# A change to a kernel

A Trainium2 kernel in raw Bass. Each change is traced through the code before it is run; then its result is given, and at the end why.

## The inputs

From the reference program:

~~~python
D_MODEL = 1024
BATCH = 1
SEQ = 512
DEPTH = 2
CHUNK = 64
RMS_EPS = 1e-6
DN_WIDTH = D_MODEL // 2
DN_DHEAD = 128
DN_HEADS = DN_WIDTH // DN_DHEAD
DN_CONV = 4
SA_WIDTH = D_MODEL // 4
SA_DHEAD = 64
SA_HEADS = SA_WIDTH // SA_DHEAD
SA_DKV = SA_DHEAD
IDX_HEADS = 4
IDX_DHEAD = 64
IDX_TOPK_MAX = 256
Q_BLOCK = 128
HG_WIDTH = D_MODEL // 4
HG_DHEAD = 64
HG_HEADS = HG_WIDTH // HG_DHEAD
D_MIX = DN_WIDTH + SA_WIDTH + HG_WIDTH
D_FF = 2816
FFN_CONV = 3
SPLIT_SIZES = (DN_WIDTH, DN_WIDTH, DN_WIDTH, DN_WIDTH, DN_HEADS, DN_HEADS,
               SA_WIDTH, SA_DKV, SA_DKV, IDX_HEADS * IDX_DHEAD, IDX_DHEAD, IDX_HEADS,
               HG_WIDTH, HG_WIDTH, HG_WIDTH, HG_WIDTH)
D_IN = sum(SPLIT_SIZES)
SPLIT_POINTS = tuple(int(p) for p in np.cumsum(SPLIT_SIZES)[:-1])
HEAD_DIM = 64
LRU_WIDTH = D_MODEL // 2
LRU_BLOCKS = LRU_WIDTH // HEAD_DIM
SB_HEADS = D_MODEL // 256
FOX_HEADS = D_MODEL // 256
SB_WIDTH = SB_HEADS * HEAD_DIM
CONV_WIDTH = 4
LRU_C = 8.0
def setup_inputs(seed=0):
    out = dict(first_inputs(seed))
    for name, value in second_inputs(seed + 1).items():
        if name != "x":
            out[name + "_2"] = value
    return out
def setup_inputs(seed=0):
    import zlib
    import numpy as np
    out = dict(_drawn_inputs(seed))
    spreads = {}
    factors = {'hg_lb': 7.337,
     'hg_norm': 2.996,
     'b_fgate_2': 34.216,
     'conv_b_2': 2.889,
     'b_rgate_2': 57.214,
     'b_igate_2': 32.888,
     'g_qk_2': 3.513}
    for name, (base, spread) in spreads.items():
        noise = np.random.default_rng([zlib.crc32(name.encode()), seed]).standard_normal(out[name].shape)
        drawn = base * np.exp(spread * noise) if base else spread * noise
        out[name] = __import__('jax').numpy.asarray(drawn.astype(out[name].dtype))
    for name, factor in factors.items():
        out[name] = (out[name] * factor).astype(out[name].dtype)
    return out
~~~

## The kernel

This version passes the check below. Parts that the changes do not touch are left out, as marked.

~~~python
from contextlib import ExitStack, contextmanager
import concourse.bass as bass
from concourse import mybir
F32 = mybir.dt.float32
F32R = mybir.dt.float32r
I32 = mybir.dt.int32
ALU = mybir.AluOpType
ACT = mybir.ActivationFunctionType
AX = mybir.AxisListType.X
P = 128
T = 512
NT = T // P
D = 1024
KD = D // P
DEPTH = 2
C = 64
NC = T // C
F = 2816
NF = F // P
# ... lines 20 to 33 left out
FFN_SLOTS = 2 * NF
# ... lines 35 to 43 stand in the diff
DN_RING = 7
# ... lines 45 to 63 left out
        self.sem = ctx.enter_context(nc.semaphore(name))
        self.name = name
        self.seen = {}
    def restart(self, key):
        self.seen[key] = [0, 0]
    def next(self, eng, n=1):
        at = self.seen.setdefault(id(eng), [0, 0])
        at[1] += n
        eng.wait_ge(self.sem, at[0] + at[1])
    def ring(self, eng, depth):
        at = self.seen.setdefault(id(eng), [0, 0])
        at[1] += 1
        if isinstance(at[0], int) and at[0] + at[1] <= depth:
            return
        eng.wait_ge(self.sem, at[0] + (at[1] - depth))
# ... lines 79 to 85 left out
def loop(eng, times, per):
    base = {}
    for e in per:
        at = e.seen.setdefault(id(eng), [0, 0])
        base[e] = at[0] + at[1]
    with eng.Fori(0, times) as i:
        for e, n in per.items():
            e.seen[id(eng)] = [i * n + base[e], 0]
        yield i
        for e, n in per.items():
            assert e.seen[id(eng)][1] == n, (e.name, e.seen[id(eng)][1], n)
    for e, n in per.items():
        e.seen[id(eng)] = [base[e] + times * n, 0]
def program(nc, a, out):
    ctx = ExitStack()
    with ctx:
        def sb(name, *shape, dt=F32):
            return ctx.enter_context(nc.sbuf_tensor(name, list(shape), dt))
        def ev(name):
            return Event(nc, ctx, name)
        ps = ctx.enter_context(nc.psum_tensor("ps", [P, 8, 512], F32))
        xT = sb("xT", P, KD, T)
        at_h = (nc.sbuf_base + 31) // 32 * 32
        hT = sb("hT", P, KD, T)
        hh = nc.alloc_sbuf_tensor_at("hh", [P, KD, T], F32R, offset=at_h)
        wring = sb("wring", P, 2, 2, 8, P)
        sq = sb("sq", P, 4, T)
# ... lines 113 to 116 left out
        ones = sb("ones", P, 512)
# ... lines 118 to 125 left out
        reset = sb("reset", P, T)
        hsel = sb("hsel", P, 4, P)
# ... lines 128 to 133 stand in the diff
        tiny = sb("tiny", 4, 2, 8)
        head = sb("head", 4, 8)
# ... lines 136 to 138 left out
        cact = sb("cact", P, 8)
# ... lines 140 to 143 left out
        AN = 30720
# ... lines 145 to 148 left out
        ah = rounded("ah", 0, NF * T)
        al = rounded("al", NF * T, NF * T)
        hl = rounded("hl", AN - 2 * KD * T, KD, T)
        wh = rounded("wh", AN - KD * T, 2, 8, P)
        wl = rounded("wl", AN - KD * T // 2, 2, 8, P)
# ... lines 154 to 171 left out
        saq = take(2, T)
# ... lines 173 to 175 left out
        sav = take(NT, 64)
# ... lines 177 to 193 left out
        sak_of = [sak, oT[:, 3, :]]
# ... lines 195 to 260 left out
        w_hi = ev("w_hi")
        w_lo = ev("w_lo")
        h_sum = ev("h_sum")
# ... lines 264 to 271 stand in the diff
        p_loaded = ev("p_loaded")
# ... lines 273 to 286 left out
        pool_order = ev("pool_order")
        par_ready = ev("par_ready")
        mm_done = ev("mm_done")
        mm_free = ev("mm_free")
        bc_done = ev("bc_done")
        bc_used = ev("bc_used")
        sq_ready = ev("sq_ready")
        sq_used = ev("sq_used")
        std_done = ev("std_done")
        rec_done = ev("rec_done")
        h_ready = ev("h_ready")
        y_ready = ev("y_ready")
        x_ready = ev("x_ready")
# ... lines 300 to 306 left out
        act_ready = ev("act_ready")
        down_done = ev("down_done")
        ix_go = ev("ix_go")
# ... lines 310 to 350 left out
        hg_turn = ev("hg_turn")
        hg_turned = ev("hg_turned")
        hg_ds = ev("hg_ds")
        hg_s = ev("hg_s")
        hg_o = ev("hg_o")
# ... lines 356 to 362 stand in the diff
        lr_sig = ev("lr_sig")
# ... lines 364 to 378 left out
        ff_sel = ev("ff_sel")
# ... lines 380 to 393 stand in the diff
        ada = a["w_ada_2"].rearrange("l (k p) f -> l p k f", p=P)
# ... lines 395 to 402 left out
        block = ctx.enter_context(nc.Block())
        @block.sync
        def _(sp):
            place = [0, 0]
            def begin(turns):
                place[:] = [turns, 0]
            def slot(halves, i=None):
                p = place[1] % 2
                turn = place[0] + place[1] // 2
                if i is not None:
                    turn = turn + i
                sp.wait_ge(w_free[p].sem, turn + 1)
# ... lines 415 to 421 stand in the diff
                return lambda p: [(wring[:, p, 0, :, 0:n], src[:, :, c0:c0 + n]),
                                  (wring[:, p, 1, :, 0:n], src[:, :, c1:c1 + n])]
            def ffn(up, down):
                with sp.Fori(0, NF // 2) as i:
                    for j in range(2):
                        slot(lambda p: [(wring[:, p, h, :, :],
# ... lines 428 to 439 stand in the diff
                         x_in.rearrange("b (n p) d -> p (b n) d", p=P)).then_inc(x_loaded.sem, 16)
            sp.wait_ge(rows_clear.sem, 1)
            def rows(dst, src):
                sp.dma_start(dst, src).then_inc(p_loaded.sem, 16)
            for l in range(DEPTH):
                A, B = prow[:, 0, l, 0, :], prow[:, 0, l, 1, :]
# ... lines 446 to 455 left out
                A, B = prow[:, 1, l, 0, :], prow[:, 1, l, 1, :]
# ... lines 457 to 469 left out
            with sp.Fori(0, DEPTH) as l:
# ... lines 471 to 480 left out
                for c in (HGQ, HGF, HGG, HGI):
                    slot(cols(w, c, c + P))
                wo = at_layer(wo1, l)
# ... lines 484 to 490 stand in the diff
                ffn(up[0], dn[0])
# ... lines 492 to 498 left out
            sp.wait_ge(out_cp.sem, 2 * NT)
# ... lines 500 to 503 left out
        def _(g):
# ... lines 505 to 540 left out
            def turn(n):
                g.wait_ge(layer_end.sem, n)
                g.sem_inc(tick.sem, 1)
                g.wait_ge(tick.sem, 1)
# ... lines 545 to 586 stand in the diff
                        src = a[key][bass.ds(l, 1)].rearrange("l (j e) i o -> e i (l j) o", e=2)[o]
                        g.dma_start(wg[64 * o:64 * o + 64, n, :, 64 * o:64 * o + 64], src)\
# ... lines 589 to 598 left out
                g.sem_inc(pad_ready.sem, 1)
                g.wait_ge(ff_sel.sem, 1)
                for h in range(4):
                    b = BIAS[h % 2]
# ... lines 603 to 608 stand in the diff
            link = Order(s, act_order)
            n_sq = [0]
            n_norm = [0]
            place = [0, 0, 0]
            n_split = [0]
            def begin(turns):
                for x in scoped:
                    x.restart(id(s))
                mm_done.seen[id(s)][1] = 1
                n_sq[0] = n_norm[0] = 0
                place[:] = [turns, 0, 0]
                n_split[0] = 0
            def split(i=None, whole=False, first=None):
                p, half = place[1] % 2, place[2]
                if half == 0:
                    turn = place[0] + place[1] // 2
                    s.wait_ge(w_loaded[p].sem, (turn + 1 if i is None else turn + i + 1) * 48)
                mm_done.ring(s, 2)
                if first:
                    first()
                s.activation(wh[:, n_split[0] % 2, :, :], wring[:, p, half, :, :], ACT.Copy).then_inc(w_hi.sem, 1)
                n_split[0] += 1
                place[1] += 1 if half or whole else 0
                place[2] = 0 if half or whole else 1
            def parts(shift=None):
                for k in range(KD):
                    h_sum.next(s)
                    if shift is None:
                        s.activation(hh[:, k, :], sq[:, k % 4, :], ACT.Copy).then_inc(h_hi.sem, 1)
                    else:
                        s.activation(hh[:, k, :], sq[:, k % 4, :], ACT.Identity, bias=shift(k))\
                            .then_inc(h_hi.sem, 1)
# ... lines 641 to 654 stand in the diff
                n_norm[0] += 1
                R, N = (NT * len(srcs), P) if rows else (P, T)
                s.activation(std[0:R, 0:N], ps[0:R, 7, 0:N], ACT.Sqrt, bias=epsc[0:R, 0:1], scale=1.0 / n)\
                    .then_inc(std_done.sem, 1)
# ... lines 659 to 679 left out
# ... lines 680 to 686 stand in the diff
                        act_ready.ring(s, 2) if h == 0 else None
                        s.activation(conv[:, h, j, :], ps[:, 2 * j + h, :], ACT.Copy, scale=up_weight(i, j, h))\
                            .then_inc(act_tap.sem, 1)
                    elif h == 0:
                        act_ready.ring(s, 2)
                        s.activation(conv[:, 0, j, :], ps[:, 2 * j, :], func).then_inc(act_gelu.sem, 1)
                def gate(j):
                    if conv_first:
                        act_in.next(s)
                        s.activation(conv[:, 0, j, :], conv[:, 0, j, :], func).then_inc(act_gelu.sem, 1)
                def pairs(i, turn, last=False):
                    for j in range(2):
                        split(turn, first=lambda: tap(i, j, 0), whole=last and j == 1)
                        gate(j)
                        split(turn, first=lambda: tap(i, j, 1), whole=last and j == 1)
                split()
                per = {mm_done: 4, act_ready: 2}
                if conv_first:
                    per[act_in] = 2
                pairs(0, None)
                with loop(s, NF // 2 - 2, per) as i:
# ... lines 708 to 717 stand in the diff
# ... lines 718 to 720 left out
            s.activation(cact[:, :], cs[:, :], ACT.Silu).then_inc(c_act.sem, 1)
            end(1)
            with s.Fori(0, DEPTH) as l:
# ... lines 724 to 797 left out
                place[1] += OUT_SLOTS
                mm_done.seen[id(s)][1] += KD
# ... lines 800 to 820 stand in the diff
# ... lines 821 to 882 left out
        def _(pe):
            place = [0, 0]
            n_split = [0]
            n_mm = [0]
            n_sq = [0]
            n_norm = [0]
            def begin(turns):
# ... lines 890 to 896 stand in the diff
                pe.wait_ge(layer_go.sem, go)
            def loaded(i=None):
                p = place[1] % 2
                turn = place[0] + place[1] // 2
                pe.wait_ge(w_loaded[p].sem, (turn + 1 if i is None else turn + i + 1) * 48)
# ... lines 902 to 907 left out
            def product(dst, w, h, wlo, hlo, first=True, last=True):
                pe.matmul(dst, w, h, start=first, stop=False)
                pe.matmul(dst, w, hlo, start=False, stop=False)
                return pe.matmul(dst, wlo, h, start=False, stop=last)
            def bank():
                mm_free.next(pe)
                b = n_mm[0] % 4
                n_mm[0] += 1
                return b
# ... lines 917 to 925 left out
            def token_tile(N):
# ... lines 927 to 931 left out
                m.then_inc(mm_done.sem, 1)
            def out_pair(src):
                p = loaded()
                for half in range(2):
                    b = bank()
                    for k in range(KD):
                        m = pe.matmul(ps[:, b, :], wring[:, p, half, k, :], src[:, k, :],
# ... lines 939 to 953 stand in the diff
                    sq_ready.next(pe)
                    if m == 0 and n_norm[0]:
                        pe.wait_ge(std_done.sem, n_norm[0])
# ... lines 957 to 960 left out
                    i.then_inc(sq_used.sem, 1)
# ... lines 962 to 971 left out
            def attention(q, k, v, second=False, beside=None):
# ... lines 973 to 998 left out
                for i in range(19):
# ... lines 1000 to 1003 left out
                    if beside:
# ... lines 1005 to 1049 stand in the diff
            pe.wait_ge(const_ready.sem, 1)
            pe.wait_ge(p_loaded.sem, 16 * DEPTH * PARAM_LOADS)
# ... lines 1052 to 1063 left out
            with pe.Fori(0, DEPTH) as l:
# ... lines 1065 to 1073 left out
                def index(i):
                    t, h = 1 + i // 4, i % 4
                    if i == 0:
                        ix_go.next(pe)
                    if i >= 2:
                        pe.wait_ge(ix_relu.sem, i - 1)
                    r, K = 64 * (h % 2), (t + 1) * P
                    pe.matmul(ps[:, 4 + 2 * (h % 2), 0:K], saqi[r:r + 64, h // 2, t * P:(t + 1) * P],
# ... lines 1082 to 1089 stand in the diff
                token_tile(P)
# ... lines 1091 to 1098 stand in the diff
                    for o, src in enumerate((gg, bet)):
                        m = pe.matmul(ps[:, 6, 8 * n + 4 * o:8 * n + 4 * o + 4], src[0:4, n * P:(n + 1) * P],
# ... lines 1101 to 1104 left out
                def ring(*key):
                    n = DN_AT[key]
                    if n >= DN_RING:
                        pe.wait_ge(dn_v.sem, n - DN_RING + 1)
                    return dn_bank(*key)
# ... lines 1110 to 1121 left out
                def block(x, h):
                    return lambda n: x[:, h, n, :]
# ... lines 1124 to 1143 left out
                for h in HEADS:
                    dn_r.next(pe)
                    turn(ring("RT", h), block(Rm, h))
                for i in range(1, 6):
# ... lines 1148 to 1155 stand in the diff
                        if i < 5:
                            four(ring("YT", i, h), block(Rm, h), block(Xm, h))
# ... lines 1158 to 1192 left out
                pe.wait_ge(rc_oc.sem, NC)
# ... lines 1194 to 1201 stand in the diff
                            if g_ >= 4:
# ... lines 1203 to 1224 left out
                for q in range(2):
# ... lines 1226 to 1233 left out
                    m.then_inc(hg_o.sem, 1)
                norm(1, bdones[:])
                norm(1, bdones[:])
                mix_ready.next(pe)
                for n in range(4):
# ... lines 1239 to 1252 stand in the diff
                norm(1, bdones[:])
                norm(1, bdones[:])
# ... lines 1255 to 1306 left out
                pe.wait_ge(std_done.sem, n_norm[0])
# ... lines 1308 to 1310 left out
                norm(2)
                mix_ready.next(pe)
# ... lines 1313 to 1319 stand in the diff
                    pe.wait_ge(out_cp.sem, n - 3)
                for k in range(4):
                    m = pe.transpose(ps[:, n % 4, k * P:(k + 1) * P],
                                     xT[:, 4 * (n % 2) + k, (n // 2) * P:(n // 2 + 1) * P], ident[:])
                m.then_inc(out_tr.sem, 1)
        @block.vector
        def _(v):
            link = Order(v, dve_order)
            def begin():
# ... lines 1329 to 1335 stand in the diff
                v.drain().then_inc(layer_end.sem, 1)
# ... lines 1337 to 1342 stand in the diff
                w = n_split[0] % 2
                n_split[0] += 1
                w_hi.next(v)
                v.tensor_tensor(wl[:, w, :, :], wring[:, p, h, :, :], wh[:, w, :, :].bitcast(F32), ALU.subtract)\
                    .then_inc(w_lo.sem, 1)
                if h or whole:
                    v.drain().then_inc(w_free[p].sem, 1)
                    half[:] = [1 - p, 0]
                else:
                    half[1] = 1
# ... lines 1353 to 1406 left out
            def softmax(lgb, prb, mxb, smb, mask, dst):
# ... lines 1408 to 1427 left out
                for i in range(20):
                    if i < 16:
                        top(i)
                    if 1 <= i < 17:
# ... lines 1432 to 1438 stand in the diff
                def later(i, j, h):
                    act_tap.next(v)
                    b, dst = filled(), conv[:, h, j, :]
# ... lines 1442 to 1446 left out
                def parted(i, j):
                    k = bass.ds(i * (2 * T) + j * T, T)
                    link(v.tensor_copy(ah[:, k], conv[:, 0, j, :]))
                    v.tensor_tensor(al[:, k], conv[:, 0, j, :], ah[:, k].bitcast(F32), ALU.subtract)\
                        .then_inc(act_ready.sem, 1)
                def product(i, j):
                    act_gelu.next(v)
                    link(v.tensor_tensor(conv[:, 0, j, :], conv[:, 0, j, :], conv[:, 1, j, :], ALU.mult))
                    parted(i, j)
                def pairs(i, before=None, last=False):
                    for j in range(2):
# ... lines 1458 to 1490 stand in the diff
                src = ps[:, 4 + n % 4, 0:P] if n < 4 else ps[:, 4 + n % 4, P:2 * P]
                v.tensor_copy(pall[:, n // 4, (n // 2) % 2, n % 2, :], src).then_inc(pt_copied.sem, 1)
# ... lines 1493 to 1499 left out
            for k in range(KD):
                v.wait_ge(xt_done.sem, k + 1)
                v.tensor_copy(xT[:, k, :], ps[:, k % 4, :]).then_inc(xt_copied.sem, 1)
            v.wait_ge(c_act.sem, 1)
# ... lines 1504 to 1509 left out
            v.tensor_tensor(lbs[:, 0, :], hgw[:, 4:6], hgw[:, 4:6], ALU.subtract)
            v.tensor_tensor(lbs[:, 1, :], hgw[:, 14:16], hgw[:, 4:6], ALU.subtract)
            end(1)
            with v.Fori(0, DEPTH) as l:
                begin()
                v.tensor_copy(par[:, :, :], pall[:, 0, bass.ds(l, 1), :, :].rearrange("p o a b -> p (o a) b"))
                v.tensor_copy(lb[:, 0, :], lbs[:, bass.ds(l, 1), :].rearrange("p o a -> p (o a)"))
                v.tensor_copy(head[:, 0:3], tiny[:, bass.ds(l, 1), 0:3].rearrange("p o a -> p (o a)"))
                v.drain()
# ... lines 1519 to 1586 left out
                for n, dst in enumerate([zT[:, j, :] for j in range(4)] + [hgq[:, j, :] for j in range(2)] + \
# ... lines 1588 to 1592 left out
                    v.sem_inc(conv_done.sem, 1)
                    pick(4)
                for j in range(2):
# ... lines 1596 to 1598 left out
# ... lines 1599 to 1607 stand in the diff
                        oT[:, 4:6, :])
                v.sem_inc(g_in.sem, 1)
# ... lines 1610 to 1795 left out
                for c in range(1, NC):
                    for q in range(2):
                        for e in range(2):
                            r, at_ = slice(64 * e, 64 * e + 64), ((c - 1) // 2) * P + q * 64
# ... lines 1800 to 1803 left out
                v.drain().then_inc(hg_s.sem, 1)
                for q in range(2):
                    hg_o.next(v)
                    v.tensor_copy(ho[:, q, :], ps[:, 4 + q, :]).then_inc(hg_oc.sem, 1)
                hg_oc.next(v, 2)
                for q in range(2):
                    root()
# ... lines 1811 to 1818 stand in the diff
                    v.tensor_copy(hT[:, k, :], ps[:, b, :])
                    free()
                    v.sem_inc(y_ready.sem, 1)
# ... lines 1822 to 1838 stand in the diff
                v.drain().then_inc(par_ready.sem, 1)
                link(v.tensor_tensor(modP[:, :], mods[:, bass.ds(l, 1), :].rearrange("p o a -> p (o a)"),
# ... lines 1841 to 1852 left out
                def mod_norm(j):
# ... lines 1854 to 1867 stand in the diff
# ... lines 1868 to 1880 left out
                def fx_norm(j):
                    dst, src = fxq if j < 2 else fxk, fxraw[:, j, :]
# ... lines 1883 to 1988 left out
                v.sem_inc(mix_ready.sem, 1)
                for k in range(KD):
# ... lines 1991 to 1993 left out
# ... lines 1994 to 2003 stand in the diff
# ... lines 2004 to 2025 left out
~~~

## The check

Each version is built for the chip and then run in the instruction-level simulator with its race detector on. The run must end, and the outputs must be finite and agree with the reference within bounds. A version can fail by a data race, a semaphore race, a deadlock, NaN or inf, wrong values, a read of memory that it has not written, or a refusal by the build. The simulator fills memory that was never written with NaN and refuses most reads of bytes that still belong to an earlier tile.

## Change 1, to the kernel above

~~~diff
--- before.py
+++ after.py
@@ -35,9 +35,10 @@
 SLOTS_1 = 16 + OUT_SLOTS + FFN_SLOTS
 SLOTS_2 = 10 + OUT_SLOTS + 2 * FFN_SLOTS
 ADA = 9 * D
-ADA_W = 512
-NA = ADA // ADA_W
-NA_PROJ = 8
+ADA_W = 384
+NA = ADA // ADA_W // 2
+AJ = ADA_W // P
+DOWN_END = [(NF * (d + 1) - 1) // KD for d in range(KD)]
 PARAM_LOADS = 25
 BIAS = (64, 0)
 HEADS = range(4)
@@ -128,6 +129,7 @@
         epsc = sb("epsc", P, 1)
         wada = sb("wada", P, 2, ADA_W)
         ada_sum = sb("ada_sum", P, ADA_W)
+        ada_out = sb("ada_out", P, ADA_W)
         mods = sb("mods", P, 2, ADA // P)
         pall = sb("pall", P, 2, 2, 2, P)
         par = sb("par", P, 2, P)
@@ -264,8 +266,7 @@
         h_hi = ev("h_hi")
         small_hi = ev("small_hi")
         ada_loaded = [ev("ada_loaded0"), ev("ada_loaded1")]
-        ada_open = ev("ada_open")
-        ada_ready = ev("ada_ready")
+        ada_step = ev("ada_step")
         ada_used = ev("ada_used")
         small_lo = ev("small_lo")
         x_loaded = ev("x_loaded")
@@ -356,7 +357,6 @@
         hg_oc = ev("hg_oc")
         mix_ready = ev("mix_ready")
         c_act = ev("c_act")
-        mod_done = ev("mod_done")
         fx_raw = ev("fx_raw")
         g_gelu = ev("g_gelu")
         lr_gates = ev("lr_gates")
@@ -380,14 +380,14 @@
         pad_ready = ev("pad_ready")
         small2_copied = ev("small2_copied")
         small_loaded = ev("small_loaded")
-        scoped = [bc_done, bc_used, ix_go, ada_ready, ada_used, w_hi, w_lo, h_sum, h_hi, small_hi, small_lo,
+        scoped = [bc_done, bc_used, ix_go, *ada_loaded, ada_step, ada_used, w_hi, w_lo, h_sum, h_hi, small_hi, small_lo,
                   dve_order, act_order, pool_order, par_ready, mm_done, mm_free, sq_ready, sq_used, std_done,
                   rec_done, h_ready, y_ready, x_ready, small_done, small_copied, conv_done, silu_done,
                   act_in, act_tap, act_gelu, act_ready, down_done, ix_done, ix_relu, ix_used, lg_done, lg_max, at_exp,
                   at_norm, at_turn, at_copied, at_pv, at_out, g_in, g_abs, g_soft, g_cum, g_turn, g_cols,
                   g_ecol, dn_q, dn_p, dn_v, dn_exp, dn_r, rc_ws, rc_u, rc_o, rc_ds, rc_s, rc_oc,
                   hg_sig, hg_f, hg_ln, hg_b, hg_sub, hg_exp, hg_qk, hg_gram, hg_pred, hg_dec, hg_edec, hg_kd,
-                  hg_turn, hg_turned, hg_ds, hg_s, hg_o, hg_oc, mix_ready, c_act, mod_done, fx_raw, g_gelu,
+                  hg_turn, hg_turned, hg_ds, hg_s, hg_o, hg_oc, mix_ready, c_act, fx_raw, g_gelu,
                   lr_gates, lr_sig, lr_tanh, lr_b, lr_y, sb_z, sb_sp, sb_l, sb_p, sb_min, sb_exp, sb_w,
                   sb_pv, sb_out, sb_used, ff_in, ff_ln, ff_sel, pad_ready, small2_copied]
         x_in = a["x"]
@@ -415,7 +415,7 @@
                 sp.sem_inc(slot_open.sem, 1)
                 for dst, src in halves(p):
                     sp.dma_start(dst, src).then_inc(w_loaded[p].sem, 16)
-                if len(halves(p)) == 2:
+                for n in range(3 - len(halves(p))):
                     sp.sem_inc(w_loaded[p].sem, 16)
                 place[1] += 1
             def cols(src, c0, c1, n=P):
@@ -428,12 +428,17 @@
                                          up[:, :, bass.ds(i * (2 * P) + (j * P + h * F), P)])
                                         for h in range(2)], i)
                 place[1] += NF - 2
-                with sp.Fori(0, NF // 2) as i:
-                    for j in range(2):
-                        slot(lambda p: [(wring[:, p, 0, 4 * h:4 * h + 4, :].rearrange("p a b -> p (a b)"),
-                                         down[bass.ds(i * (2 * P) + j * P, P), h * 512:(h + 1) * 512])
-                                        for h in range(2)], i)
-                place[1] += NF - 2
+                rows_ = down.rearrange("(k p) d -> p k d", p=P)
+                for n in range(NF):
+                    runs = []
+                    for f in range(KD * n, KD * n + KD):
+                        d, k = f // NF, f % NF
+                        if runs and runs[-1][0] == d:
+                            runs[-1][2] += 1
+                        else:
+                            runs.append([d, k, 1, f % KD])
+                    slot(lambda p: [(wring[:, p, 0, j:j + m, :], rows_[:, k:k + m, d * P:(d + 1) * P])
+                                    for d, k, m, j in runs])
             def at_layer(src, l):
                 return src[bass.ds(l, 1)].rearrange("l p k f -> (l p) k f")
             sp.dma_start(arena[:, 0:NT * D].rearrange("p (n d) -> p n d", n=NT),
@@ -484,7 +489,7 @@
                 for c in range(0, D, 2 * P):
                     slot(cols(wo, c, c + P))
                 ffn(at_layer(up1, l), dn1[bass.ds(l, 1)].rearrange("l f d -> (l f) d"))
-            with sp.Fori(0, DEPTH) as l:
+            for l in range(DEPTH):
                 begin(l * (SLOTS_2 // 2) + DEPTH * SLOTS_1 // 2)
                 up = [up2[bass.ds(l, 1), j].rearrange("l p k f -> (l p) k f") for j in range(2)]
                 dn = [dn2[bass.ds(l, 1), j].rearrange("l f d -> (l f) d") for j in range(2)]
@@ -545,42 +550,23 @@
                 for s in scoped:
                     g.sem_clear(s.sem)
                 g.sem_inc(layer_go.sem, 1)
-            def modulation(l):
-                src = ada[bass.ds(l, 1)].rearrange("l p k f -> (l p) k f")
-                def load(k, col):
-                    g.dma_start(wada[:, k % 2, :], src[:, k, col]).then_inc(ada_loaded[k % 2].sem, 16)
-                def block(i, last=False):
-                    steps = [i * (2 * KD - 1)]
-                    def link(ins):
-                        ins.then_inc(pool_order.sem, 1)
-                        steps[0] = steps[0] + 1
-                        g.wait_ge(pool_order.sem, steps[0])
-                    for k in range(KD):
-                        if k < KD - 1:
-                            load(k + 1, bass.ds(i * ADA_W, ADA_W))
-                        elif not last:
-                            load(0, bass.ds(i * ADA_W + ADA_W, ADA_W))
-                        w, c_ = wada[:, k % 2, :], cact[:, k:k + 1].broadcast_to([P, ADA_W])
-                        if k == 0:
-                            g.wait_ge(ada_used.sem, i + 1)
-                            g.sem_inc(ada_open.sem, 1)
-                        g.wait_ge(ada_loaded[k % 2].sem, l * (8 * NA * KD) + i * (8 * KD) + 16 * (k // 2 + 1))
-                        link(g.tensor_tensor(w if k else ada_sum[:, :], w, c_, ALU.mult))
-                        if k:
-                            link(g.tensor_tensor(ada_sum[:, :], ada_sum[:, :], w, ALU.add))
-                    g.sem_inc(ada_ready.sem, 1)
-                g.sem_inc(ada_used.sem, 1)
-                load(0, slice(0, ADA_W))
-                with g.Fori(0, NA - 1) as i:
-                    block(i)
-                block(NA - 1, last=True)
+            def conditioning(src, col, first):
+                for n in range(NA * KD):
+                    i, m = first + n, n % KD
+                    if i >= 2:
+                        g.wait_ge(ada_step.sem, i - 1)
+                    at_ = n // KD * ADA_W
+                    g.dma_start(wada[:, i % 2, :], src[:, m, bass.ds(col + at_, ADA_W)])\
+                        .then_inc(ada_loaded[i % 2].sem, 16)
             turn(3)
             with g.Fori(0, DEPTH) as l:
-                modulation(l)
+                conditioning(ada[0], l * (ADA // 2), 0)
                 turn(l * 3 + 6)
-            with g.Fori(0, DEPTH) as l:
+            for l in range(DEPTH):
                 g.dma_start(wsm[:, :, :], w2[bass.ds(l, 1)].rearrange("l p k f -> (l p) k f")[:, :, FXF:FXF + 4])\
                     .then_inc(small_loaded.sem, 16)
+                if l + 1 < DEPTH:
+                    conditioning(ada[l + 1], 0, 0)
                 for n, key in enumerate(("w_rgate_2", "w_igate_2")):
                     for o in range(2):
                         g.wait_ge(h_ready.sem, 16)
@@ -603,6 +589,8 @@
                     g.dma_start(fxq[b:b + 1, h, :], fF[h:h + 1, :]).then_inc(small_loaded.sem, 16)
                     g.dma_start(fxk[b + 32:b + 33, h, :], fneg[h:h + 1, :]).then_inc(small_loaded.sem, 16)
                 g.wait_ge(small_loaded.sem, l * 208 + 208)
+                if l + 1 < DEPTH:
+                    conditioning(ada[l + 1], ADA // 2, NA * KD)
                 turn(l * 3 + 12)
         @block.scalar
         def _(s):
@@ -641,14 +629,16 @@
             def end(go):
                 s.drain().then_inc(layer_end.sem, 1)
                 s.wait_ge(layer_go.sem, go)
+            def square(src):
+                if n_sq[0] >= 4:
+                    s.wait_ge(sq_used.sem, n_sq[0] - 3)
+                s.activation(sq[:, n_sq[0] % 4, :], src, ACT.Square).then_inc(sq_ready.sem, 1)
+                n_sq[0] += 1
             def norm(srcs, n, before=None, rows=False):
                 for k, src in enumerate(srcs):
                     if before:
                         before(k)
-                    if n_sq[0] >= 4:
-                        s.wait_ge(sq_used.sem, n_sq[0] - 3)
-                    s.activation(sq[:, n_sq[0] % 4, :], src, ACT.Square).then_inc(sq_ready.sem, 1)
-                    n_sq[0] += 1
+                    square(src)
                 s.wait_ge(sq_used.sem, n_sq[0])
                 if n_norm[0]:
                     s.wait_ge(rec_done.sem, n_norm[0])
@@ -680,7 +670,7 @@
             def up_weight(i, j, h):
                 at_ = P + B_TAP + h * NF + j
                 return par[:, :, :].rearrange("p a b -> p (a b)")[:, bass.ds(i * 2 + at_, 1)]
-            def ffn(func, conv_first):
+            def ffn(func, conv_first, after=None):
                 s.preload_act_table(func)
                 def tap(i, j, h):
                     if conv_first:
@@ -708,10 +698,11 @@
                     pairs(i + 1, i)
                 place[1] += NF - 4 - 2
                 pairs(NF // 2 - 1, None, True)
-                with loop(s, NF // 2 - 1, {mm_done: 2}) as i:
-                    split(i, whole=True)
-                    split(i, whole=True)
-                place[1] += NF - 2 - 2
+                for n in range(NF):
+                    if n + 2 < NF:
+                        split(whole=True)
+                    if after and n in DOWN_END:
+                        after(DOWN_END.index(n))
             def gates_softplus(dst, tmp, bias):
                 link(s.activation(tmp[0:4, :], dst[0:4, :], ACT.Abs))
                 link(s.activation(tmp[0:4, :], tmp[0:4, :], ACT.Exp, scale=-1.0))
@@ -800,21 +791,26 @@
                 split()
                 norm([xT[:, k, :] for k in range(KD)], D, lambda k: x_ready.next(s))
                 parts()
-                ffn(ACT.Gelu_apprx_tanh, True)
-                tiles = [7, 0, 1, 2, 3, 4, 5, 6]
-                norm([hT[:, k, :] for k in tiles], D, lambda k: y_ready.next(s))
+                def down_square(d):
+                    y_ready.next(s)
+                    square(hT[:, d, :])
+                ffn(ACT.Gelu_apprx_tanh, True, down_square)
+                norm([], D)
                 end(l + 2)
-            with s.Fori(0, DEPTH) as l:
+            for l in range(DEPTH):
                 begin(l * (SLOTS_2 // 2) + DEPTH * SLOTS_1 // 2)
                 split()
                 par_ready.next(s)
                 norm([xT[:, k, :] for k in range(KD)], D)
                 parts(lambda k: modP[:, k:k + 1])
-                ffn(ACT.Silu, False)
+                def down_square(d):
+                    x_ready.next(s)
+                    square(xT[:, d, :])
+                ffn(ACT.Silu, False, down_square)
+                norm([], D)
+                split()
                 s.wait_ge(small_loaded.sem, l * 208 + 16)
                 s.activation(wsh[:, :, :], wsm[:, :, :], ACT.Copy).then_inc(small_hi.sem, 1)
-                norm([xT[:, k, :] for k in range(KD)], D, lambda k: x_ready.next(s))
-                split()
                 parts(lambda k: modP[:, 24 + k:25 + k])
                 for j in range(7):
                     split()
@@ -890,7 +886,7 @@
                 for x in scoped:
                     x.restart(id(pe))
                 place[:] = [turns, 0]
-                n_split[0] = n_mm[0] = n_sq[0] = n_norm[0] = n_mod[0] = 0
+                n_split[0] = n_mm[0] = n_sq[0] = n_norm[0] = 0
                 pe.sem_inc(mm_done.sem, 1)
             def end(go):
                 pe.drain().then_inc(layer_end.sem, 1)
@@ -939,15 +935,18 @@
                                       start=k == 0, stop=k == KD - 1)
                     m.then_inc(mm_done.sem, 1)
                 pe.drain().then_inc(w_free[p].sem, 1)
+            def norm_part(k, n, lhsT=None):
+                sq_ready.next(pe)
+                if k == 0 and n_norm[0]:
+                    pe.wait_ge(std_done.sem, n_norm[0])
+                pe.matmul(ps[:, 7, :], ones[:, 0:P] if lhsT is None else lhsT, sq[:, n_sq[0] % 4, :],
+                          start=k == 0, stop=k == n - 1).then_inc(sq_used.sem, 1)
+                n_sq[0] += 1
+                if k == n - 1:
+                    n_norm[0] += 1
             def norm(n, lhsT=None):
                 for k in range(n):
-                    sq_ready.next(pe)
-                    if k == 0 and n_norm[0]:
-                        pe.wait_ge(std_done.sem, n_norm[0])
-                    pe.matmul(ps[:, 7, :], ones[:, 0:P] if lhsT is None else lhsT, sq[:, n_sq[0] % 4, :],
-                              start=k == 0, stop=k == n - 1).then_inc(sq_used.sem, 1)
-                    n_sq[0] += 1
-                n_norm[0] += 1
+                    norm_part(k, n, lhsT)
             def row_norms(n):
                 R = NT * n
                 for m in range(n):
@@ -1005,45 +1004,50 @@
                         beside(i)
                     if i >= 3:
                         weighted(i - 3)
-            n_mod = [0]
-            def modulate(b, n=1):
-                for i in range(n_mod[0], n_mod[0] + n):
-                    ada_ready.next(pe)
-                    for j in range(ADA_W // P):
-                        m = pe.matmul(ps[:, b, i * (ADA_W // P) + j:i * (ADA_W // P) + j + 1],
-                                      ada_sum[:, j * P:(j + 1) * P], ones[:, 0:1], start=True, stop=True)
-                    m.then_inc(ada_used.sem, 1)
-                n_mod[0] += n
-                if n_mod[0] in (NA_PROJ, NA):
-                    pe.drain().then_inc(mod_done.sem, 1)
-            def ffn():
+            def conditioned(n):
+                ada_step.next(pe, KD)
+                for j in range(AJ):
+                    m = pe.matmul(ps[:, 5, bass.ds(n * AJ + j, 1)], ada_out[:, j * P:(j + 1) * P], ones[:, 0:1],
+                                  start=True, stop=True)
+                m.then_inc(ada_used.sem, 1)
+            def ffn(ada=False, squares=True):
                 tile(first=True)
                 for j in range(3):
                     tile()
-                with loop(pe, NF // 2 - 1, {mm_free: 4, w_lo: 4}) as i:
+                per = {mm_free: 4, w_lo: 4}
+                if ada:
+                    per[ada_step] = KD
+                with loop(pe, NF // 2 - 1, per) as i:
                     for j in range(4):
                         tile()
+                        if ada and j == 1:
+                            conditioned(i)
                 place[1] += NF
-                base = mm_free.seen[id(pe)]
-                pe.wait_ge(mm_free.sem, base[0] + base[1] + 4)
-                def down(k, first=False, last=False):
+                for n in range(NF):
                     w = parts_ready()
-                    act_ready.next(pe)
-                    for d in range(KD):
-                        m = product(ps[:, d, :], wh[:, w, d, :], ah[:, k], wl[:, w, d, :], al[:, k], first, last)
-                        if last:
+                    for j in range(KD):
+                        d, k = (KD * n + j) // NF, (KD * n + j) % NF
+                        if k == 0:
+                            b = bank()
+                        if d == 0:
+                            act_ready.next(pe)
+                        at_ = slice(k * T, (k + 1) * T)
+                        first = pe.matmul(ps[:, b, :], wh[:, w, j, :], ah[:, at_], start=k == 0, stop=False)
+                        if j == 0 and n:
+                            first.then_inc(mm_done.sem, 1)
+                        pe.matmul(ps[:, b, :], wh[:, w, j, :], al[:, at_], start=False, stop=False)
+                        m = pe.matmul(ps[:, b, :], wl[:, w, j, :], ah[:, at_], start=False, stop=k == NF - 1)
+                        if k == NF - 1:
                             m.then_inc(down_done.sem, 1)
-                    if last:
-                        pe.drain().then_inc(mm_done.sem, 1)
-                    else:
-                        m.then_inc(mm_done.sem, 1)
-                for j in range(2):
-                    down(slice(j * T, (j + 1) * T), first=j == 0)
-                with loop(pe, NF // 2 - 2, {act_ready: 2, w_lo: 2}) as i:
-                    for j in range(2):
-                        down(bass.ds(i * (2 * T) + (j + 2) * T, T))
-                for j in range(NF - 2, NF):
-                    down(slice(j * T, (j + 1) * T), last=j == NF - 1)
+                    if squares and n - 1 in DOWN_END:
+                        norm_part(DOWN_END.index(n - 1), KD)
+                    if ada and n == 1:
+                        conditioned(NA - 2)
+                    if ada and n == 12:
+                        conditioned(NA - 1)
+                pe.drain().then_inc(mm_done.sem, 1)
+                if squares:
+                    norm_part(KD - 1, KD)
                 place[1] += NF
             for p in range(2):
                 pe.sem_inc(w_free[p].sem, 1)
@@ -1082,8 +1086,6 @@
                               saki[r:r + 64, 0:K], start=True, stop=True).then_inc(ix_done.sem, 1)
                 for n in range(22):
                     tile()
-                    if n % 3 == 0:
-                        modulate(5)
                     if 1 <= n <= 12:
                         index(n - 1)
                 token_tile(P)
@@ -1091,8 +1093,7 @@
                 place[1] += 16
                 small_copied.next(pe)
                 pe.wait_ge(ix_relu.sem, 12)
-                attention(lambda h: saq[:, h // 2, :], lambda h: sak_of[h % 2], lambda kt, h: sav[:, kt, :],
-                          beside=lambda i: modulate(0) if i in (3, 8, 13) else None)
+                attention(lambda h: saq[:, h // 2, :], lambda h: sak_of[h % 2], lambda kt, h: sav[:, kt, :])
                 g_cum.next(pe)
                 pe.wait_ge(at_copied.sem, 16)
                 for n in range(NT):
@@ -1148,8 +1149,6 @@
                     for h in HEADS:
                         have("RT", h) if i == 1 else have("YT", i - 1, h)
                         four(ring("X", i, h), block(mt, h), block(Tm, h))
-                    if i < 5:
-                        modulate(0)
                     for h in HEADS:
                         have("X", i, h)
                         four(ring("Y", i, h), block(Xm, h), block(Rm, h))
@@ -1194,8 +1193,6 @@
                 row_norms(4)
                 for q in range(2):
                     for i in range(7):
-                        if (q, i) in ((0, 1), (0, 5), (1, 3)):
-                            modulate(0)
                         hg_qk.next(pe)
                         for h in range(2):
                             g_ = 7 * 2 * q + 2 * i + h
@@ -1239,14 +1236,12 @@
                     out_pair(oT)
                 norm(KD)
                 norm(KD)
-                ffn()
-                norm(KD)
+                ffn(ada=True)
                 end(l + 2)
-            with pe.Fori(0, DEPTH) as l:
+            for l in range(DEPTH):
                 begin(l * (SLOTS_2 // 2) + DEPTH * SLOTS_1 // 2)
                 norm(KD)
-                ffn()
-                norm(KD)
+                ffn(ada=l + 1 < DEPTH)
                 tile(first=True)
                 for n in range(5):
                     tile()
@@ -1313,7 +1308,7 @@
                 for n in range(4):
                     out_pair(o2)
                 norm(KD)
-                ffn()
+                ffn(ada=l + 1 < DEPTH, squares=False)
                 end(l + 4)
             for n in range(2 * NT):
                 if n >= 4:
@@ -1329,7 +1324,7 @@
                 for x in scoped:
                     x.restart(id(v))
                 mm_done.seen[id(v)][1] = 1
-                n_mm[0] = n_split[0] = 0
+                n_mm[0] = n_split[0] = n_ada[0] = 0
                 half[:] = [0, 0]
                 v.sem_inc(mm_free.sem, 4)
             def end(go):
@@ -1337,6 +1332,7 @@
                 v.wait_ge(layer_go.sem, go)
             n_mm = [0]
             n_split = [0]
+            n_ada = [0]
             half = [0, 0]
             def split(whole=False):
                 p, h = half
@@ -1432,7 +1428,22 @@
                         scale(i - 1)
                     if i >= 4:
                         take_out(i - 4)
-            def ffn(conv_first=False):
+            def conditioning():
+                i = n_ada[0]
+                n_ada[0] += 1
+                k = i % KD
+                ada_loaded[i % 2].next(v, 16)
+                ada_step.ring(v, 1)
+                if k == 0:
+                    i = v.tensor_scalar(ada_sum[:, :], wada[:, 0, :], cact[:, 0:1], None, ALU.mult)
+                else:
+                    if k == KD - 1:
+                        ada_used.ring(v, 1)
+                    i = v.scalar_tensor_tensor((ada_out if k == KD - 1 else ada_sum)[:, :], wada[:, k % 2, :],
+                                               cact[:, k:k + 1], ada_sum[:, :], ALU.mult, ALU.add)
+                i.then_inc(ada_step.sem, 1)
+            def ffn(dst, evicted, conv_first=False, ada=False):
+                beside = conditioning if ada else lambda: None
                 def w(i, j, h, s_):
                     o = A_TAP + 2 * NF * s_ + h * NF + j
                     return par[:, :, :].rearrange("p a b -> p (a b)")[:, bass.ds(i * 2 + o, 1)]
@@ -1458,33 +1469,55 @@
                         if conv_first:
                             later(i, j, 0)
                             v.sem_inc(act_in.sem, 1)
+                            beside()
                             split(whole=last and j == 1)
+                            beside()
                             if j or before is not None:
                                 product(i if j else before, 1 - j)
+                            beside()
                             later(i, j, 1)
+                            beside()
                             split(whole=last and j == 1)
                         else:
                             split(whole=last and j == 1)
+                            beside()
                             act_gelu.next(v)
                             b = filled(2)
                             link(v.tensor_tensor(conv[:, 0, j, :], conv[:, 0, j, :], ps[:, b, :], ALU.mult))
                             v.sem_inc(mm_free.sem, 2)
+                            beside()
                             split(whole=last and j == 1)
+                            beside()
                             parted(i, j)
+                            beside()
                 split()
                 per = {mm_done: 4, w_hi: 4, dve_order: 4, act_gelu: 2}
                 if conv_first:
                     per[act_tap], per[dve_order] = 4, 8
+                if ada:
+                    per.update({ada_loaded[0]: 4 * 16, ada_loaded[1]: 4 * 16, ada_step: KD, ada_used: 1})
                 pairs(0)
                 with loop(v, NF // 2 - 2, per) as i:
                     pairs(i + 1, i)
+                if ada:
+                    n_ada[0] += KD * (NF // 2 - 3)
                 pairs(NF // 2 - 1, NF // 2 - 2, True)
                 if conv_first:
                     product(NF // 2 - 1, 1)
                 v.drain()
-                with loop(v, NF // 2 - 1, {w_hi: 2}):
-                    split(whole=True)
-                    split(whole=True)
+                for n in range(NF):
+                    if n in DOWN_END:
+                        down_done.next(v)
+                        evicted(DOWN_END.index(n), ps[:, n_mm[0] % 4, :])
+                        n_mm[0] += 1
+                        v.drain().then_inc(mm_free.sem, 1)
+                    if n + 2 < NF:
+                        split(whole=True)
+                    if 2 <= n < 2 + KD:
+                        beside()
+                    if ada and n == 18:
+                        v.wait_ge(ada_used.sem, n_ada[0] // KD)
+                        v.tensor_copy(dst, ps[:, 5, 0:AJ * NA])
                 mm_done.seen[id(v)][1] += NF
             for n in range(8):
                 v.wait_ge(pt_done.sem, 8)
@@ -1599,9 +1632,6 @@
                     v.tensor_copy(hgi[:, :, j * P:(j + 1) * P], ps[:, b, :].rearrange("p (n c) -> p n c", n=NT))
                     free()
                 v.wait_ge(silu_done.sem, 20)
-                mod_done.next(v)
-                cut = NA_PROJ * ADA_W // P
-                v.tensor_copy(mods[:, bass.ds(l, 1), 0:cut].rearrange("p o a -> p (o a)"), ps[:, 5, 0:cut])
                 v.drain().then_inc(small_copied.sem, 1)
                 pick(3 * (TOPK // 8 + 1) + 1)
                 softmax(lg, pr, mx, sm, lambda t: score[:, t - 1, 0:(t + 1) * P] if t else chunkadd[:],
@@ -1811,8 +1841,6 @@
                     link(v.scalar_tensor_tensor(ho[:, q, :], ho[:, q, :], par[:, 1, B_HGN:B_HGN + 1], rstd[:, :],
                                                 ALU.mult, ALU.mult))
                     v.tensor_tensor(oT[:, 6 + q, :], ho[:, q, :], hgg[:, q, :], ALU.mult)
-                mod_done.next(v)
-                v.tensor_copy(mods[:, bass.ds(l, 1), cut:].rearrange("p o a -> p (o a)"), ps[:, 0, cut:ADA // P])
                 v.drain().then_inc(mix_ready.sem, 1)
                 for k in range(KD):
                     b = filled()
@@ -1822,17 +1850,14 @@
                 split()
                 post_norm(lambda k: par[:, 0, A_G + 8 + k:A_G + 9 + k])
                 pre_norm(lambda k: par[:, 0, A_G + 16 + k:A_G + 17 + k])
-                ffn(conv_first=True)
-                for n, k in enumerate((7, 0, 1, 2, 3, 4, 5, 6)):
-                    if n == 0:
-                        down_done.next(v, 8)
-                    v.tensor_copy(hT[:, k, :], ps[:, k, :]).then_inc(y_ready.sem, 1)
-                v.drain()
+                def to_norm(d, src):
+                    v.tensor_copy(hT[:, d, :], src).then_inc(y_ready.sem, 1)
+                ffn(mods[:, 0, bass.ds(l * (ADA // P // 2), ADA // P // 2)], to_norm, conv_first=True, ada=True)
                 post_norm(lambda k: par[:, 0, A_G + 24 + k:A_G + 25 + k])
                 end(l + 2)
             def gated(src, j, k):
                 return v.scalar_tensor_tensor(xT[:, k, :], src, cG[:, j, k:k + 1], xT[:, k, :], ALU.mult, ALU.add)
-            with v.Fori(0, DEPTH) as l:
+            for l in range(DEPTH):
                 begin()
                 v.tensor_copy(par[:, :, :], pall[:, 1, bass.ds(l, 1), :, :].rearrange("p o a b -> p (o a) b"))
                 v.tensor_copy(head[:, 0:3], tiny[:, bass.ds(l, 1), 0:3].rearrange("p o a -> p (o a)"))
@@ -1854,14 +1879,11 @@
                     pre_norm(lambda k: cA[:, j, k:k + 1], lambda k: modP[:, 24 * j + k:24 * j + k + 1])
                 split()
                 mod_norm(0)
-                ffn()
-                down_done.next(v, 8)
-                for k in (7, 0, 1, 2, 3, 4, 5, 6):
-                    gated(ps[:, k, :], 0, k)
+                def columns(j):
+                    return mods[:, 1, j * (ADA // P // 2):(j + 1) * (ADA // P // 2)]
+                ffn(columns(0), lambda d, src: gated(src, 0, d).then_inc(x_ready.sem, 1), ada=l + 1 < DEPTH)
                 v.memset(wg[:, :, :, :], 0.0)
                 v.drain()
-                for k in range(KD):
-                    v.sem_inc(x_ready.sem, 1)
                 small_hi.next(v)
                 v.tensor_tensor(wsl[:, :, :], wsm[:, :, :], wsh[:, :, :].bitcast(F32), ALU.subtract)\
                     .then_inc(small_lo.sem, 1)
@@ -1994,10 +2016,7 @@
                     v.sem_inc(x_ready.sem, 1)
                 split()
                 mod_norm(2)
-                ffn()
-                down_done.next(v, 8)
-                for k in range(KD):
-                    gated(ps[:, k, :], 2, k)
+                ffn(columns(1), lambda d, src: gated(src, 2, d), ada=l + 1 < DEPTH)
                 end(l + 4)
             res = arena[:, 0:NT * D].rearrange("p (n d) -> p n d", n=2 * NT)
             for n in range(2 * NT):
~~~

### Trace

1. Hunks in order.
- Constants: `ADA_W` 384, `NA` 12, `AJ` 3, `DOWN_END`.
- Buffers and events: `ada_out` added. `ada_step` replaces `ada_open`/`ada_ready`, `mod_done` goes, `ada_loaded` becomes scoped.
- SP: filler increments of `w_loaded`; down weights loaded as column blocks; second layer loop unrolled.
- GpSimd: arithmetic removed, only loads of `wada` remain.
- ACT: `square`, and squares during the down product.
- PE: `norm_part`, `conditioned` (bank 5), down product in banks 0-3, `modulate` calls removed.
- DVE: `conditioning`, per-block eviction, copy of bank 5 to `mods`.

2. Sizes. 9216/384/2 = 12 blocks, 12·3 = 36 columns, and `ADA // P // 2` = 36. Per partition `wada` loses 1024 bytes, `ada_sum` loses 512 and `ada_out` adds 1536: net 0. `DOWN_END` = [2,5,8,10,13,16,19,21].

3. Down loads. At n=0 there is one run, d=0, k=0..7. At n=2, f=16..23 gives d=0, k=16..21 (j=0, m=6) and d=1, k=0..1 (j=6, m=2). At n=21, f=168..175 gives d=7, k=14..21. A slot has one or two runs. `for n in range(3 - len(halves(p)))` adds 32 or 16, so each slot totals 48, as `w_loaded` waits expect. PE uses the same d and k for chunk j, and `"(k p) d -> p k d"` puts row p of block k on partition p. The product computes the right block.

4. Split counts. There is one split before `ffn` and one inside it, then four per pair over 11 pairs: 46, which is 44 tiles plus down 0 and 1. The down loop splits for n=0..19: 20 more, total 66. ACT `place[1]`: 1+2+2+16+3 = 24, then 20 gives 44 = 2·NF. Both `whole` splits in the last pair line up. Traced parity of `n_split` is even on ACT (34) and PE (30), as is the real 66.

5. Is `wh` reused early? Split s writes slot s%2, and `mm_done.ring(s, 2)` waits for value s. One of those is the initial increment, so products 0..s-2 are counted. Product n is now counted by `first.then_inc(mm_done.sem, 1)` at n+1. The Trainium skill on TensorE states that matmuls complete in program order, so all reads of product n are over. Increments are 21 plus the drain = 22, matching DVE's `+= NF`. DVE's `wl` write follows `w_hi` from ACT, so it is covered too.

6. Can that later signal deadlock? Split n+2 needs the first matmul of product n+1, which needs split n+1, which needs only product n-1 counted, by product n. Norm part d comes on PE after product DOWN_END[d]+1. ACT reaches square d after split DOWN_END[d]+2, which needs the first matmul of product DOWN_END[d]+1, already issued. At n=2: DVE waits for `down_done` from product 2, whose split was made at iteration 0. At n=21: PE finishes product 21, drains, then waits for square 7, which needs only the eviction. No cycle.

7. Banks. PE takes 8 more banks through `mm_free.next`, and DVE frees 8 with `v.drain().then_inc(mm_free.sem, 1)`. Traced tile counts are 8 on PE and 12 on DVE, both 0 mod 4, as is the real 44; d uses bank d%4 on both engines. Block 4 waits for block 0's eviction. The first block's `bank()` needs tile 40 freed. ACT's fixed `2 * j + h` stays valid, since 8 is a multiple of four. Interleaved groups sit in banks 0-3, 5 and 7, so no start clears another open sum.

8. Activations. `if d == 0: act_ready.next(pe)` waits 22 times, once per k. Later d values reuse blocks already seen. `ah` and `al` stay untouched until the product ends. `hh` overlays `hT`, but the first `to_norm` write follows a down matmul, after every up tile.

9. Squares. Square m waits `sq_used` ≥ m-3 from m = 4 on, protecting `sq[m % 4]`. `norm_part(0)` waits `std_done` for the earlier read of bank 7, and `norm([], D)` waits for all eight uses and for `rec_done`. `y_ready` or `x_ready` is attached to each eviction instruction, in order d=0..7, the order ACT reads. The last FFN has `squares=False` and neither `after` nor an increment.

10. Conditioning count. `pairs` calls `beside` four times per j in either branch: 8 per pair, 88 in 11 pairs, plus 8 at n=2..9, giving 96 = 12·8. In the loop `per` expects 64 and 64 from the loads, 8 steps and 1 use, which matches the trips. `n_ada` adds 64 for the eight untraced trips. `dve_order` is unaffected, as these instructions do not call `link`.

11. Are `wada` and `ada_sum` ordered? Load i waits `ada_step` ≥ i-1, so step i-2 has read that slot. Each slot has its own semaphore with one DMA in flight, and DVE waits for a further 16. Does DVE read `ada_sum` before the last write lands? The Trainium skill warns that same-engine read after write needs a wait. `ada_step.ring(v, 1)` waits on each previous step (step 1 waits for 1, step 8 for 8), which closes it.

12. `ada_out`. PE waits 8(n+1) steps; DVE's last step of block i waits `ada_used` ≥ i. PE runs blocks 0..9 in its ten trips, 10 after product 1, and 11 after product 12. DVE's step 88 needs block 9, consumed after tile 41. Step 96 at n=9 needs block 10, after product 1. At n=18 DVE waits for 12, or 24 in the second FFN of a layer; product 12 needs only splits made by iteration 10. This closes without a cycle.

13. Bank 5. Block 11 is the last write before the copy into `dst`, and the wait on `ada_used` precedes the read. The drain at n=19 completes the copy before the square at n=21 releases PE's last norm part, or `end` drains. Earlier readers, such as the `ho` copies, precede `mix_ready`. No collision in the printed lines.

14. Values. The first loop's trip l fills `mods[:, 0, 36l..36l+35]` from half l of layer 0; the second loop's l=0 fills row 1 in two halves. Row 0 is complete before its first `modP`, and row 1 before l=1. At l=1 PE, DVE and GpSimd all skip the work. `cact` is finished before `end(1)`.

15. GpSimd order at l=0: `wsm`, 96 loads during FFN 1, weights after `h_ready` 16, then 96 more after the `small_loaded` wait. The second batch starts at i=96, waiting for step 95, already made. Nothing printed that GpSimd owes before FFN 1 ends lies behind the first batch. ACT moves `split()` before `small_hi`, and that split waits only for loaded weights and the down products. `ada_loaded` is cleared in `turn` only after DVE, which consumed every load, reached `layer_end`, and DVE restarts its count.

16. Unrolling makes `l` an integer; the printed bodies restart scoped events and counters in `begin`. Left-out bodies cannot be checked for leftover `mod_done` or `NA_PROJ` uses. The riskiest new access is ACT's rewrite of `wh` after a signal on the next product's first matmul, closed by in-order matmul completion. No fault was found, so a pass is forecast.

Verdict before the run: it passes the check (chance of passing: 82 in 100).

### Result

The version deadlocked.

~~~text
DeadlockException: Deadlock detected!
simulate(): machine quiescent with 5 timeline(s) still parked — deadlock:
  The program has branches, so an instruction said to be still to come may never run.
  Core 0: PL is stuck at I-1742 (DMACopy, kernel.py:559): it waits for descriptor-ring space: Sem111 is 128 and must be >= 896.
  Core 0: ACT is stuck at I-19766 (FusedRegOps, just before kernel.py:678): act_ready (Sem151) is 3 and must be >= 4. DVE I-16340 (TensorTensor, kernel.py:1461) adds 1 on each pass of its loop, and DVE is stuck in that loop at I-16407; 29 more instructions would add to it.
  Core 0: SP is stuck at I-430 (EventSemaphore, just before kernel.py:417): w_free1 (Sem103) is 45 and must be >= 46. PE I-7759 (Drain, just before kernel.py:934) adds 1 on each pass of its loop, and PE is stuck in that loop at I-8079; 93 more instructions would add to it.
  Core 0: DVE is stuck at I-16407 (RegisterAlu, just before kernel.py:1442): ada_loaded1 (Sem111) is 128 and must be >= 144. PL I-1646 (DMACopy, kernel.py:559) adds 16 on each pass of its loop, and PL is stuck in that loop at I-1742; 143 more instructions would add to it.
  Core 0: PE is stuck at I-8079 (RegisterAlu, just before kernel.py:905): w_lo (Sem106) is 43 and must be >= 44. DVE I-14850 (TensorTensor, kernel.py:1342) adds 1 on each pass of its loop, and DVE is stuck in that loop at I-16407; 241 more instructions would add to it.
~~~

## Trying a fix

GpSimd (PL) is parked on a `wada` load, waiting for ring space until Sem111 reaches 896; DVE's line names Sem111 `ada_loaded1`, at 128. One trip of GpSimd's first layer loop issues `NA * KD` = 96 loads, 48 per slot, adding 768 to each semaphore. Since 896 = 768 + 128, the ring-space wait counts across trips, while `turn` cleared the semaphore. Trip 1 therefore stops after eight slot-1 loads; DVE's 144 is the ninth, and PE, ACT and SP queue behind DVE. The hunk adding `*ada_loaded` to `scoped` set this off; step 15 checked only DVE's restart. A repair can leave both semaphores uncleared and make DVE's waits cumulative: `l * 768` in the first loop, 1536 before the second. The other printed GpSimd DMAs use unscoped `small_loaded`.

~~~diff
--- before.py
+++ after.py
@@ -381,5 +381,5 @@
         small2_copied = ev("small2_copied")
         small_loaded = ev("small_loaded")
-        scoped = [bc_done, bc_used, ix_go, *ada_loaded, ada_step, ada_used, w_hi, w_lo, h_sum, h_hi, small_hi, small_lo,
+        scoped = [bc_done, bc_used, ix_go, ada_step, ada_used, w_hi, w_lo, h_sum, h_hi, small_hi, small_lo,
                   dve_order, act_order, pool_order, par_ready, mm_done, mm_free, sq_ready, sq_used, std_done,
                   rec_done, h_ready, y_ready, x_ready, small_done, small_copied, conv_done, silu_done,
@@ -1546,4 +1546,6 @@
             with v.Fori(0, DEPTH) as l:
                 begin()
+                for e in ada_loaded:
+                    e.seen[id(v)] = [l * (8 * NA * KD), 0]
                 v.tensor_copy(par[:, :, :], pall[:, 0, bass.ds(l, 1), :, :].rearrange("p o a b -> p (o a) b"))
                 v.tensor_copy(lb[:, 0, :], lbs[:, bass.ds(l, 1), :].rearrange("p o a -> p (o a)"))
@@ -1856,4 +1858,6 @@
                 post_norm(lambda k: par[:, 0, A_G + 24 + k:A_G + 25 + k])
                 end(l + 2)
+            for e in ada_loaded:
+                e.seen[id(v)] = [DEPTH * (8 * NA * KD), 0]
             def gated(src, j, k):
                 return v.scalar_tensor_tensor(xT[:, k, :], src, cG[:, j, k:k + 1], xT[:, k, :], ALU.mult, ALU.add)
~~~

Both semaphores now only rise, so the ring-space wait for 896 is met in trip 1. DVE counts from 768·l, then from 1536 through the 192 loads of the second loop's first layer, ending at 3072 per slot. `loop` now adds its index to a base holding `l`, a form the starting kernel's GpSimd waits already used. The unrolled second loop has not run yet and may hide another fault, which is the main remaining risk. Chance of passing: 80 in 100.

The patched version passed the check.

The pass confirms that the kernel completes with both `ada_loaded` semaphores left uncleared and DVE counting on; the patched version was not run on a chip. The patch cures the fault, adds no order and gives up only the scoping of `ada_loaded`. No run tested the two count hunks apart. The increment of the printed `wg` DMA stands in a left-out line, so the try's sentence on the other printed GpSimd DMAs rests there on the 208 per layer: one `wsm`, four `wg` and eight `fxq` and `fxk` DMAs at 16 each. The try's "step 15 checked only DVE's restart" is false: that step also noted that DVE "consumed every load, reached `layer_end`".

## Why change 1 failed

A ring-space threshold runs on across a `g.sem_clear`, so a semaphore that has counted GpSimd DMAs must not be cleared while a later ring-space wait still counts it. The rule comes from the message. Before the change `ada_loaded` stood outside `scoped`, and the waits on it ran on with `l`. The Trainium skill's DMA page places GpSimd's descriptor rings in SBUF. Whether the wait is an instruction or the simulator's model is not shown, so a hang on the chip is unclear.

The trace in hindsight. Step 15 stopped short: "`ada_loaded` is cleared in `turn` only after DVE, which consumed every load, reached `layer_end`, and DVE restarts its count." That holds for DVE, but the step took it as enough to make the clear safe and did not ask what reuse of GpSimd's descriptor ring depends on.

The printed code gave a hint. The earlier version left `ada_loaded` out of `scoped` and waited for `l * (8 * NA * KD) + i * (8 * KD)` plus the step's share. `small_loaded`, also raised by GpSimd DMAs, stays unscoped and is awaited at `l * 208 + 208`.

Step 1 noted "`ada_loaded` becomes scoped", but step 11 checked only the DVE and buffer ordering. Step 10's 64 and 64 for the traced loop trip recount correctly, and so do the 96 steps; the patched version keeps them. Step 16 called ACT's rewrite of `wh` the riskiest new access and forecast a pass, although the newly cleared DMA semaphores were what failed.

To carry over. When a change starts clearing a semaphore that GpSimd DMAs increment, check the descriptor-ring space waits as well as the kernel's own waits, because this message shows their thresholds running on across the clear.
